# Weight-tile slot ring for the expert phase widened to twelve slots by reusing the adaLN staging and accumulator buffers

A Trainium2 kernel in Tile, reviewed for correctness before it was run.

## The reference

~~~python
import jax, jax.numpy as jnp
from jax import lax
import numpy as np
D_MODEL = 2048
BATCH = 1
SEQ = 256
DEPTH = 1
N_HEADS = 8
N_KV_HEADS = 2
HEAD_DIM = 128
ATTN_WIDTH = N_HEADS * HEAD_DIM
KV_WIDTH = N_KV_HEADS * HEAD_DIM
ROPE_THETA = 500000.0
ROPE_FRACTION = 4
IDX_HEADS = 16
IDX_DIM = 64
TOPK_MAX = 256
Q_BLOCK = 128
POOL_GROUPS = 4
POOL_WINDOWS = (2, 4, 8, 16)
POOL_WIDTH = D_MODEL - ATTN_WIDTH
POOL_GROUP_DIM = POOL_WIDTH // POOL_GROUPS
MIX_WIDTH = ATTN_WIDTH + POOL_WIDTH
N_EXPERT_GROUPS = 4
EXPERTS_PER_GROUP = 8
N_EXPERTS = N_EXPERT_GROUPS * EXPERTS_PER_GROUP
EXPERT_TOPK = 2
D_EXPERT = 512
NORM_EPS = 1e-6
PROJ_SPLITS = (ATTN_WIDTH, KV_WIDTH, KV_WIDTH, IDX_HEADS * IDX_DIM, IDX_DIM, IDX_HEADS, POOL_WIDTH)
PROJ_WIDTH = sum(PROJ_SPLITS)
kernel_name = "hymba_dsa_pool_hiermoe_adaln"
def rmsnorm(x, g):
    xf = x.astype(jnp.float32)
    y = xf * lax.rsqrt(jnp.mean(xf * xf, axis=-1, keepdims=True) + NORM_EPS)
    return y.astype(x.dtype) * g
def modulate(xn, shift, scale):
    return xn * (1.0 + scale[:, None, :]) + shift[:, None, :]
def rope_partial(x, pos):
    d = x.shape[-1]
    rd = d // ROPE_FRACTION
    half = rd // 2
    inv = jnp.float32(ROPE_THETA) ** (-(jnp.arange(half, dtype=jnp.float32) * 2.0) / rd)
    ang = pos[:, None] * inv[None, :]
    cos = jnp.cos(ang)[None, :, None, :]
    sin = jnp.sin(ang)[None, :, None, :]
    xr = x[..., :rd].astype(jnp.float32)
    x1, x2 = xr[..., :half], xr[..., half:]
    rot = jnp.concatenate([x1 * cos - x2 * sin, x2 * cos + x1 * sin], axis=-1).astype(x.dtype)
    return jnp.concatenate([rot, x[..., rd:]], axis=-1)
def dsa_attention(q, k, v, qi, ki, wi):
    B, S = q.shape[0], q.shape[1]
    n_sel = min(TOPK_MAX, S // 4)
    nb = S // Q_BLOCK
    rep = N_HEADS // N_KV_HEADS
    def to_blocks(a):
        return jnp.moveaxis(a.reshape((B, nb, Q_BLOCK) + a.shape[2:]), 1, 0)
    t_blocks = jnp.arange(S, dtype=jnp.int32).reshape(nb, Q_BLOCK)
    s_pos = jnp.arange(S, dtype=jnp.int32)
    b_ix = jnp.arange(B)[:, None, None]
    idx_scale = (IDX_DIM ** -0.5) * (IDX_HEADS ** -0.5)
    attn_scale = HEAD_DIM ** -0.5
    kif = ki.astype(jnp.float32)
    def one_block(args):
        qb, qib, wib, tb = args
        logits = jnp.einsum('bthd,bsd->bths', qib.astype(jnp.float32), kif)
        score = jnp.einsum('bths,bth->bts', jax.nn.relu(logits), wib.astype(jnp.float32)) * idx_scale
        causal = s_pos[None, :] <= tb[:, None]
        score = jnp.where(causal[None], score, -jnp.inf)
        _, sel = lax.top_k(score, n_sel)
        valid = sel <= tb[None, :, None]
        kg = k[b_ix, sel].astype(jnp.float32)
        vg = v[b_ix, sel].astype(jnp.float32)
        qg = qb.reshape(B, Q_BLOCK, N_KV_HEADS, rep, HEAD_DIM).astype(jnp.float32)
        s = jnp.einsum('btgrd,btkgd->btgrk', qg, kg) * attn_scale
        s = jnp.where(valid[:, :, None, None, :], s, -jnp.inf)
        p = jax.nn.softmax(s, axis=-1)
        o = jnp.einsum('btgrk,btkgd->btgrd', p, vg).astype(qb.dtype)
        return o.reshape(B, Q_BLOCK, ATTN_WIDTH)
    out = lax.map(one_block, (to_blocks(q), to_blocks(qi), to_blocks(wi), t_blocks))
    return jnp.moveaxis(out, 0, 1).reshape(B, S, ATTN_WIDTH)
def multiscale_pool(p, w_pool, pool_scale):
    B, S = p.shape[0], p.shape[1]
    pg = p.reshape(B, S, POOL_GROUPS, POOL_GROUP_DIM).astype(jnp.float32)
    cs = jnp.cumsum(pg, axis=1)
    cs_pad = jnp.pad(cs, ((0, 0), (1, 0), (0, 0), (0, 0)))
    win = jnp.array(POOL_WINDOWS, dtype=jnp.int32)
    t = jnp.arange(S, dtype=jnp.int32)[:, None]
    lo = jnp.maximum(t + 1 - win[None, :], 0)
    lag = cs_pad[:, lo, jnp.arange(POOL_GROUPS)[None, :], :]
    count = jnp.minimum(t + 1, win[None, :]).astype(jnp.float32)
    mixed = (cs - lag) / count[None, :, :, None] - pg
    y = jnp.einsum('bsgc,gcd->bsgd', mixed.astype(p.dtype), w_pool) * pool_scale
    return y.reshape(B, S, POOL_WIDTH)
def hier_moe(h, w_grp, w_exp, w1, w3, w2):
    B, S, D = h.shape
    ht = h.reshape(-1, D)
    pg = jax.nn.softmax((ht @ w_grp).astype(jnp.float32), axis=-1)
    g_sel = jnp.argmax(pg, axis=-1)
    p_g = jnp.max(pg, axis=-1)
    el = (ht @ w_exp).astype(jnp.float32).reshape(-1, N_EXPERT_GROUPS, EXPERTS_PER_GROUP)
    el_sel = jnp.take_along_axis(el, g_sel[:, None, None], axis=1)[:, 0]
    pe = jax.nn.softmax(el_sel, axis=-1)
    top_p, top_i = lax.top_k(pe, EXPERT_TOPK)
    top_w = top_p / jnp.sum(top_p, axis=-1, keepdims=True) * p_g[:, None]
    eid = g_sel[:, None] * EXPERTS_PER_GROUP + top_i
    combine = jnp.einsum('tke,tk->te', jax.nn.one_hot(eid, N_EXPERTS, dtype=jnp.float32), top_w)
    y = jnp.zeros((ht.shape[0], D), jnp.float32)
    for e in range(N_EXPERTS):
        a = jax.nn.silu(ht @ w1[e]) * (ht @ w3[e])
        y = y + combine[:, e:e + 1] * (a @ w2[e]).astype(jnp.float32)
    return y.astype(h.dtype).reshape(B, S, D)
def setup_inputs(seed: int = 0) -> dict:
    key = jax.random.key(seed)
    ks = jax.random.split(key, 20)
    f32 = jnp.float32
    L, D = DEPTH, D_MODEL
    nrm = lambda k, shape, s: jax.random.normal(k, shape, f32) * s
    return {
        "x": nrm(ks[0], (BATCH, SEQ, D), 1.0),
        "c": nrm(ks[1], (BATCH, D), 1.0),
        "w_ada": nrm(ks[2], (L, D, 6 * D), 0.5 * D ** -0.5),
        "b_ada": nrm(ks[3], (L, 6 * D), 0.02),
        "norm1_g": 1.0 + nrm(ks[4], (L, D), 0.02),
        "w_in": nrm(ks[5], (L, D, PROJ_WIDTH), D ** -0.5),
        "q_norm_g": 1.0 + nrm(ks[6], (L, HEAD_DIM), 0.02),
        "k_norm_g": 1.0 + nrm(ks[7], (L, HEAD_DIM), 0.02),
        "w_pool": nrm(ks[8], (L, POOL_GROUPS, POOL_GROUP_DIM, POOL_GROUP_DIM), POOL_GROUP_DIM ** -0.5),
        "pool_scale": 1.0 + nrm(ks[9], (L, POOL_GROUPS, POOL_GROUP_DIM), 0.02),
        "w_out": nrm(ks[10], (L, MIX_WIDTH, D), MIX_WIDTH ** -0.5),
        "norm2_g": 1.0 + nrm(ks[11], (L, D), 0.02),
        "w_grp": nrm(ks[12], (L, D, N_EXPERT_GROUPS), D ** -0.5),
        "w_exp": nrm(ks[13], (L, D, N_EXPERTS), D ** -0.5),
        "w1": nrm(ks[14], (L, N_EXPERTS, D, D_EXPERT), D ** -0.5),
        "w3": nrm(ks[15], (L, N_EXPERTS, D, D_EXPERT), D ** -0.5),
        "w2": nrm(ks[16], (L, N_EXPERTS, D_EXPERT, D), D_EXPERT ** -0.5),
    }
def reference(x, c, w_ada, b_ada, norm1_g, w_in, q_norm_g, k_norm_g, w_pool, pool_scale,
              w_out, norm2_g, w_grp, w_exp, w1, w3, w2):
    B, S, D = x.shape
    pos = jnp.arange(S, dtype=jnp.float32)
    offsets = [int(o) for o in np.cumsum(PROJ_SPLITS)[:-1]]
    for l in range(DEPTH):
        ada = jax.nn.silu(c) @ w_ada[l] + b_ada[l]
        sh1, sc1, gt1, sh2, sc2, gt2 = jnp.split(ada, 6, axis=-1)
        h = modulate(rmsnorm(x, norm1_g[l]), sh1, sc1)
        proj = h @ w_in[l]
        q, k, v, qi, ki, wi, p = jnp.split(proj, offsets, axis=-1)
        q = rope_partial(rmsnorm(q.reshape(B, S, N_HEADS, HEAD_DIM), q_norm_g[l]), pos)
        k = rope_partial(rmsnorm(k.reshape(B, S, N_KV_HEADS, HEAD_DIM), k_norm_g[l]), pos)
        v = v.reshape(B, S, N_KV_HEADS, HEAD_DIM)
        qi = rope_partial(qi.reshape(B, S, IDX_HEADS, IDX_DIM), pos)
        ki = rope_partial(ki.reshape(B, S, 1, IDX_DIM), pos)[:, :, 0]
        attn_out = dsa_attention(q, k, v, qi, ki, wi)
        pool_out = multiscale_pool(p, w_pool[l], pool_scale[l])
        mix = jnp.concatenate([attn_out, pool_out], axis=-1) @ w_out[l]
        x = x + gt1[:, None, :] * mix
        h2 = modulate(rmsnorm(x, norm2_g[l]), sh2, sc2)
        x = x + gt2[:, None, :] * hier_moe(h2, w_grp[l], w_exp[l], w1[l], w3[l], w2[l])
    return x
_drawn_inputs = setup_inputs
def setup_inputs(seed=0):
    import zlib
    import numpy as np
    out = dict(_drawn_inputs(seed))
    spreads = {}
    factors = {'norm1_g': 6.034, 'q_norm_g': 8.0, 'k_norm_g': 8.0, 'pool_scale': 6.636, 'norm2_g': 4.154}
    for name, (base, spread) in spreads.items():
        noise = np.random.default_rng([zlib.crc32(name.encode()), seed]).standard_normal(out[name].shape)
        drawn = base * np.exp(spread * noise) if base else spread * noise
        out[name] = __import__('jax').numpy.asarray(drawn.astype(out[name].dtype))
    for name, factor in factors.items():
        out[name] = (out[name] * factor).astype(out[name].dtype)
    return out
~~~

## The kernel before

This version passed the check below.

~~~python
from contextlib import ExitStack
import numpy as np
import concourse.bass as bass
import concourse.tile as tile
from concourse import mybir
from concourse._compat import with_exitstack
F32 = mybir.dt.float32
I32 = mybir.dt.int32
AF = mybir.ActivationFunctionType
ALU = mybir.AluOpType
AX = mybir.AxisListType.X
PSUM = bass.MemoryType.PSUM
P = 128
D = 2048
NT = 2
S = 256
KC = D // P
HD = 128
NH = 8
NKV = 2
IH = 16
IDD = 64
NSEL = 64
W_IDX = IH * IDD + IDD + IH
W_QKV = (NH + 2 * NKV) * HD
W_POOL = 1024
NG = 4
EPG = 8
NE = 32
DE = 512
CAP = 32
RB = 4
QE = 4
NQ = NE // QE
EPS = 1e-6
FILL = -1e30
MARK = -3e38
THRESH = -2e38
C_ID, C_TRI, C_ROPE, C_IOTA, C_DG, C_DE, C_END = 0, 128, 256, 352, 384, 388, 396
POOL_WINDOWS = (2, 4, 8, 16)
EDGE = 16
def shape_constants():
    p = np.arange(P)
    k = np.zeros((P, C_END), np.float32)
    k[:, C_ID:C_ID + P] = np.eye(P)
    k[:, C_TRI:C_TRI + P] = p[:, None] < p[None, :]
    off = C_ROPE
    for i in range(NT):
        pos = (p + i * P).astype(np.float32)
        for rd in (HD // 4, IDD // 4):
            half = rd // 2
            inv = np.float32(500000.0) ** (-(np.arange(half, dtype=np.float32) * np.float32(2.0)) / np.float32(rd))
            ang = pos[:, None] * inv[None, :].astype(np.float32)
            k[:, off:off + half] = np.cos(ang)
            k[:, off + half:off + rd] = np.sin(ang)
            off += rd
    k[:, C_IOTA:C_IOTA + CAP] = np.arange(CAP) + 1
    k[:, C_DG:C_DG + NG] = NG - np.arange(NG)
    k[:, C_DE:C_DE + EPG] = EPG - np.arange(EPG)
    band = np.zeros((P, 4, P + 2 * EDGE), np.float32)
    s = np.arange(S)[:, None]
    t = np.arange(S)[None, :]
    for g, w in enumerate(POOL_WINDOWS):
        a = np.where((s <= t) & (s > t - w), 1.0 / np.minimum(t + 1, w), 0.0) - (s == t)
        band[:, g, 0:P] = a[P:, P:]
        band[:, g, P:P + EDGE] = a[:P, :EDGE]
        band[:, g, P + EDGE:] = a[:P, P:P + EDGE]
    return k, band.reshape(P, 4 * (P + 2 * EDGE))
@with_exitstack
def layer_kernel(ctx: ExitStack, tc: tile.TileContext, x, c, w_ada, b_ada, norm1_g, w_in, q_norm_g,
                 k_norm_g, w_pool, pool_scale, w_out, norm2_g, w_grp, w_exp, w1, w3, w2,
                 kconst, kband, out):
    nc = tc.nc
    x, out = x[0], out[0]
    w_ada, b_ada, w_in, w_out = w_ada[0], b_ada[0], w_in[0], w_out[0]
    w_pool, w_grp, w_exp, w1, w3, w2 = w_pool[0], w_grp[0], w_exp[0], w1[0], w3[0], w2[0]
    one = ctx.enter_context(tc.tile_pool(name="one", bufs=1))
    wp = ctx.enter_context(tc.tile_pool(name="wp", bufs=4))
    fp = ctx.enter_context(tc.tile_pool(name="fp", bufs=3))
    rot = ctx.enter_context(tc.tile_pool(name="rot", bufs=2))
    ps1 = ctx.enter_context(tc.tile_pool(name="ps1", bufs=1, space=PSUM))
    ps2 = ctx.enter_context(tc.tile_pool(name="ps2", bufs=2, space=PSUM))
    def wtile(shape):
        return wp.tile(shape, F32, tag="w", name="w")
    FILL_SLOTS = [("f", fp)] * 3
    EARLY_SLOTS = FILL_SLOTS + [("acc", rot)] * 2
    LATE_SLOTS = FILL_SLOTS + [("Pp", one)]
    MOE_SLOTS = [(t, one) for t in ("Pq", "Pp", "H1")] + [("w", wp)] * 4 + [("H0", one)]
    FIRST_SLOTS = MOE_SLOTS + [("B8", one), ("acc", rot)] + [("f", fp)] * 3
    nslot = {}
    def slot(shape, ring):
        n = nslot.get(id(ring), 0)
        nslot[id(ring)] = n + 1
        tag, pool = ring[n % len(ring)]
        return pool.tile(shape, F32, tag=tag, name="w")
    def bank(shape, tag):
        return ps1.tile(shape, F32, tag=tag, name=tag, bufs={"mm": 2, "sm": 1, "fl": 1}[tag])
    def banks(shape):
        return ps2.tile(shape, F32, tag="b2", name="b2")
    def t2(shape=(P, 512)):
        return rot.tile(list(shape), F32, tag="t2", name="t2", bufs=4)
    def r4(shape):
        return rot.tile(shape, F32, tag="R4", name="r4", bufs=3)
    vec = one.tile([40, P], F32, name="vec")
    nc.sync.dma_start(vec[0:16], c[0].rearrange("(k p) -> k p", p=P))
    kc = one.tile([P, C_END], F32, name="kc")
    nc.sync.dma_start(kc, kconst)
    ident = kc[:, C_ID:C_ID + P]
    tri = kc[:, C_TRI:C_TRI + P]
    ones = one.tile([P, P], F32, name="ones")
    nc.vector.memset(ones, 1.0)
    neg = one.tile([P, P], F32, name="neg")
    nc.vector.tensor_scalar(neg, tri, FILL, None, op0=ALU.mult)
    xs = one.tile([P, NT, D], F32, tag="X", name="xs")
    for i in range(NT):
        nc.sync.dma_start(xs[:, i], x[i * P:(i + 1) * P])
    nc.sync.dma_start(vec[16:32], norm1_g[0].rearrange("(k p) -> k p", p=P))
    nc.sync.dma_start(vec[32:40], pool_scale[0].rearrange("g (k p) -> (g k) p", p=P))
    bvec = one.tile([32, P], F32, name="bvec")
    nc.sync.dma_start(bvec, b_ada[0:2 * D].rearrange("(k p) -> k p", p=P))
    cs = one.tile([16, P], F32, name="cs")
    nc.scalar.activation(cs, vec[0:16], AF.Silu)
    pt = bank([P, 256], "sm")
    nc.tensor.transpose(pt[:, 0:16], cs, ident[0:16, 0:16])
    sT = one.tile([P, KC], F32, name="sT")
    nc.vector.tensor_copy(sT, pt[:, 0:16])
    def ada_pieces(sec, c0, width, acc, ring):
        nk = 2048 // width
        def piece(q):
            w = slot([P, nk, width], ring)
            nc.sync.dma_start(
                w, w_ada[q * nk * P:(q + 1) * nk * P, sec * D + c0:sec * D + c0 + width].rearrange("(k p) n -> p k n", p=P))
            for kk in range(nk):
                k = q * nk + kk
                if k == 0:
                    nc.vector.tensor_scalar(acc, w[:, kk], sT[:, 0:1], None, op0=ALU.mult)
                else:
                    nc.vector.scalar_tensor_tensor(acc, w[:, kk], sT[:, k:k + 1], acc, op0=ALU.mult, op1=ALU.add)
        return [lambda q=q: piece(q) for q in range(KC // nk)]
    s1T = one.tile([P, KC], F32, name="s1T")
    sh1T = one.tile([P, KC], F32, name="sh1T")
    BLOCKS = [(0, 2), (2, 2), (4, 4), (8, 4), (12, 4)]
    bacc = one.tile([P, 2, 2, 512], F32, tag="B8", name="bacc")
    def block_ada(b):
        k0, nk = BLOCKS[b]
        acc = bacc[:, b % 2]
        width = nk * P
        ring = EARLY_SLOTS if b < 2 else FILL_SLOTS
        return ada_pieces(1, k0 * P, width, acc[:, 1, 0:width], ring) + ada_pieces(0, k0 * P, width, acc[:, 0, 0:width], ring)
    def block_scales(b):
        k0, nk = BLOCKS[b]
        acc = bacc[:, b % 2]
        pt = bank([P, 2, nk], "sm")
        for sec in (1, 0):
            for j in range(nk):
                nc.tensor.matmul(pt[:, sec, j:j + 1], lhsT=acc[:, sec, j * P:(j + 1) * P], rhs=ones[:, 0:1],
                                 start=True, stop=True)
        sl = slice(k0, k0 + nk)
        nc.vector.scalar_tensor_tensor(s1T[:, sl], pt[:, 1], 1.0, b1T[:, 16 + k0:16 + k0 + nk], op0=ALU.add, op1=ALU.add)
        nc.vector.tensor_mul(s1T[:, sl], s1T[:, sl], g1T[:, sl])
        nc.vector.tensor_add(sh1T[:, sl], pt[:, 0], b1T[:, k0:k0 + nk])
    pt = bank([P, 256], "sm")
    nc.tensor.transpose(pt[:, 0:40], vec, ident[0:40, 0:40])
    nc.tensor.transpose(pt[:, 64:96], bvec, ident[0:32, 0:32])
    vT = one.tile([P, 96], F32, name="vT")
    nc.vector.tensor_copy(vT[:, 0:40], pt[:, 0:40])
    nc.vector.tensor_copy(vT[:, 64:96], pt[:, 64:96])
    g1T, plT, b1T = vT[:, 16:32], vT[:, 32:40], vT[:, 64:96]
    vb2 = one.tile([12, 512], F32, name="vb2")
    nc.sync.dma_start(vb2[0:4], norm2_g[0].rearrange("(k n) -> k n", n=512))
    nc.sync.dma_start(vb2[4:12], b_ada[3 * D:5 * D].rearrange("(k n) -> k n", n=512))
    pt = bank([P, RB, 12], "sm")
    for r in range(RB):
        nc.tensor.transpose(pt[:, r], vb2.rearrange("k (q r) -> k r q", r=RB)[:, r], ident[0:12, 0:12])
    v2T = one.tile([P, 12, RB], F32, name="v2T")
    nc.vector.tensor_copy(v2T, pt.rearrange("p r k -> p k r"))
    def rms(ss, n, name):
        r = one.tile([P, ss.shape[1]], F32, name=name)
        nc.vector.tensor_scalar(r, ss, 1.0 / n, EPS, op0=ALU.mult, op1=ALU.add)
        nc.scalar.activation(r, r, AF.Sqrt)
        nc.vector.reciprocal(r, r)
        return r
    xn = one.tile([P, NT, D], F32, tag="N", name="xn")
    ss1 = one.tile([P, NT], F32, name="ss1")
    for i in range(NT):
        nc.scalar.activation(xn[:, i], xs[:, i], AF.Square, accum_out=ss1[:, i:i + 1])
        rs1 = rms(ss1[:, i:i + 1], D, f"rs1{i}")
        nc.scalar.activation(xn[:, i], xs[:, i], AF.Copy, scale=rs1)
    for piece in block_ada(0):
        piece()
    results = {}
    def gate_end(sec, acc, name):
        gt = one.tile([P, D], F32, tag="gate", name=name)
        for n in range(4):
            brow = t2([1, 512])
            nc.sync.dma_start(brow, b_ada[sec * D + n * 512:sec * D + (n + 1) * 512].unsqueeze(0))
            pt = bank([P, 512], "fl")
            nc.tensor.matmul(pt, lhsT=ones, rhs=acc[:, n * 512:(n + 1) * 512], start=True, stop=False)
            nc.tensor.matmul(pt, lhsT=ones[0:1], rhs=brow, start=False, stop=True)
            nc.scalar.copy(gt[:, n * 512:(n + 1) * 512], pt)
        results[name] = gt
    def vec_end(acc, bias, gain, name):
        av = acc.rearrange("p (k q r) -> p k r q", q=P, r=RB)
        pt = bank([P, KC], "fl")
        for k in range(KC):
            nc.tensor.matmul(pt[:, k:k + 1], lhsT=av[:, k // RB, k % RB], rhs=ones[:, 0:1], start=True, stop=True)
        v = one.tile([P, KC], F32, name=name)
        if gain is None:
            nc.vector.tensor_add(v, pt, bias)
        else:
            nc.vector.scalar_tensor_tensor(v, pt, 1.0, bias, op0=ALU.add, op1=ALU.add)
            nc.vector.tensor_mul(v, v, gain)
        results[name] = v
    fill_ring = list(FILL_SLOTS)
    def fill_steps():
        v2 = lambda j: v2T[:, 4 * j:4 * j + 4].rearrange("p k r -> p (k r)")
        for name, sec in (("gt1", 2), ("sc2T", 4), ("sh2T", 3), ("gt2", 5)):
            acc = rot.tile([P, D], F32, tag="acc", name="acc")
            yield from ada_pieces(sec, 0, D, acc, fill_ring)
            if sec == 5:
                results["gt2 sums"] = acc
            elif sec == 2:
                yield lambda: gate_end(sec, acc, name)
            elif sec == 4:
                yield lambda: vec_end(acc, v2(2), v2(0), name)
            else:
                yield lambda: vec_end(acc, v2(1), None, name)
    steps = fill_steps()
    def fill(n):
        for _ in range(n):
            step = next(steps, None)
            if step is not None:
                step()
    def rope(v, heads, half, i, off):
        cosb = kc[:, C_ROPE + i * 48 + off:C_ROPE + i * 48 + off + half][:, None, :].to_broadcast([P, heads, half])
        sinb = kc[:, C_ROPE + i * 48 + off + half:C_ROPE + i * 48 + off + 2 * half][:, None, :].to_broadcast([P, heads, half])
        a, bb = v[:, :, 0:half], v[:, :, half:2 * half]
        t = r4([P, 4, 17 * 8]) if heads * half <= 17 * 8 else r4([P, 4, 160])
        tv = [t[:, j, 0:heads * half].rearrange("p (h d) -> p h d", d=half) for j in range(4)]
        nc.vector.tensor_mul(tv[0], a, cosb)
        nc.vector.tensor_mul(tv[1], bb, sinb)
        nc.vector.tensor_mul(tv[2], bb, cosb)
        nc.vector.tensor_mul(tv[3], a, sinb)
        nc.vector.tensor_sub(a, tv[0], tv[1])
        nc.vector.tensor_add(bb, tv[2], tv[3])
    NPR = IH // 2
    NHK = NH + NKV
    sels = []
    def indexer():
        qiT = one.tile([P, NPR, S], F32, tag="B8", name="qiT")
        kiT = one.tile([P, S], F32, name="kiT")
        wis = one.tile([P, NT, IH], F32, name="wis")
        for i in range(NT):
            rope(pidx[:, i, 0:17 * IDD].rearrange("p (h d) -> p h d", d=IDD), 17, 8, i, 32)
            kid = t2([P, 2, IDD])
            nc.vector.tensor_copy(kid, pidx[:, i, 1024:1088][:, None, :].to_broadcast([P, 2, IDD]))
            nc.vector.tensor_scalar(wis[:, i], pidx[:, i, 1088:1104], 1.0 / 32.0, None, op0=ALU.mult)
            pk = bank([P, P], "sm")
            nc.tensor.transpose(pk, kid.rearrange("p a d -> p (a d)"), ident)
            nc.vector.tensor_copy(kiT[:, i * P:(i + 1) * P], pk)
            pt = banks([P, NPR, P])
            for pr in range(NPR):
                nc.tensor.transpose(pt[:, pr], pidx[:, i, pr * P:(pr + 1) * P], ident)
            nc.scalar.copy(qiT[:, :, i * P:(i + 1) * P], pt)
        for i in range(NT):
            n = P * (i + 1)
            score = rot.tile([P, S], F32, tag="score", name="score")
            sc = score[:, 0:n]
            for pp in range(NPR // 2):
                pl = banks([P, 2, 2, S])
                for u in range(2):
                    pr = pp * 2 + u
                    for hf in range(2):
                        nc.tensor.matmul(pl[:, hf, u, 0:n], lhsT=qiT[hf * 64:(hf + 1) * 64, pr, i * P:(i + 1) * P],
                                         rhs=kiT[hf * 64:(hf + 1) * 64, 0:n], start=True, stop=True)
                rl = r4([P, 2, 2, S])
                for hf in range(2):
                    nc.scalar.activation(rl[:, hf, :, 0:n], pl[:, hf, :, 0:n], AF.Relu)
                for u in range(2):
                    for hf in range(2):
                        h = (pp * 2 + u) * 2 + hf
                        if h == 0:
                            nc.vector.tensor_scalar(sc, rl[:, hf, u, 0:n], wis[:, i, 0:1], None, op0=ALU.mult)
                        else:
                            nc.vector.scalar_tensor_tensor(sc, rl[:, hf, u, 0:n], wis[:, i, h:h + 1], sc, op0=ALU.mult, op1=ALU.add)
            nc.vector.tensor_add(score[:, i * P:n], score[:, i * P:n], neg)
            m8 = rot.tile([P, 8], F32, tag="m8", name="m8")
            for r in range(NSEL // 8):
                nc.vector.max(out=m8, in_=sc)
                nc.vector.match_replace(out=sc, in_to_replace=m8, in_values=sc, imm_value=MARK)
            nc.vector.tensor_scalar(sc, sc, THRESH, FILL, op0=ALU.is_gt, op1=ALU.mult)
            nc.vector.tensor_tensor(score[:, i * P:n], score[:, i * P:n], neg, op=ALU.min)
            sels.append(score)
    qkT = {}
    def norm_qk():
        qkg = one.tile([P, 2, HD], F32, name="qkg")
        nc.sync.dma_start(qkg[:, 0], q_norm_g.to_broadcast([P, HD]))
        nc.sync.dma_start(qkg[:, 1], k_norm_g.to_broadcast([P, HD]))
        qT = one.tile([P, NH, S], F32, tag="Pi", name="qT")
        kT = one.tile([P, NKV, S], F32, name="kT")
        for i in range(NT):
            qk = pqkv[:, i, 0:NHK * HD]
            ssq = one.tile([P, NHK], F32, name=f"ssq{i}")
            sq = r4([P, HD])
            for h in range(NHK):
                nc.scalar.activation(sq, qk[:, h * HD:(h + 1) * HD], AF.Square, accum_out=ssq[:, h:h + 1])
            rq = rms(ssq, HD, f"rq{i}")
            for h in range(NHK):
                v = pqkv[:, i, h * HD:(h + 1) * HD]
                nc.vector.scalar_tensor_tensor(v, v, rq[:, h:h + 1], qkg[:, 0 if h < NH else 1], op0=ALU.mult, op1=ALU.mult)
            rope(qk.rearrange("p (h d) -> p h d", d=HD), NHK, 16, i, 0)
            pt = banks([P, NH, P])
            for h in range(NH):
                nc.tensor.transpose(pt[:, h], pqkv[:, i, h * HD:(h + 1) * HD], ident)
            nc.scalar.copy(qT[:, :, i * P:(i + 1) * P], pt)
            pk = bank([P, NKV, P], "sm")
            for g in range(NKV):
                nc.tensor.transpose(pk[:, g], pqkv[:, i, (NH + g) * HD:(NH + g + 1) * HD], ident)
            nc.scalar.copy(kT[:, :, i * P:(i + 1) * P], pk)
        qkT["q"], qkT["k"] = qT, kT
    hTs = [one.tile([P, KC // 2, S], F32, tag=f"H{h}", name="hT") for h in range(2)]
    pidx = one.tile([P, NT, W_IDX], F32, tag="Pi", name="pidx")
    pqkv = one.tile([P, NT, W_QKV], F32, tag="Pq", name="pqkv")
    ppool = one.tile([P, NT, W_POOL], F32, tag="Pp", name="ppool")
    parts = []
    for t, base, width in ((pidx, W_QKV, W_IDX), (pqkv, 0, W_QKV), (ppool, W_QKV + W_IDX, W_POOL)):
        for c0 in range(0, width, 512):
            parts.append((t, base + c0, c0, min(512, width - c0)))
    for b, (k0, nk) in enumerate(BLOCKS):
        block_scales(b)
        pt = banks([P, 4, S])
        for j in range(nk):
            for i in range(NT):
                nc.tensor.transpose(pt[:, j, i * P:(i + 1) * P], xn[:, i, (k0 + j) * P:(k0 + j + 1) * P], ident)
        for j in range(nk):
            k = k0 + j
            nc.scalar.activation(hTs[k // 8][:, k % 8], pt[:, j], AF.Identity, scale=s1T[:, k:k + 1], bias=sh1T[:, k:k + 1])
        nxt = block_ada(b + 1) if b + 1 < len(BLOCKS) else []
        for pi, (dst, wc, c0, width) in enumerate(parts):
            w = wtile([P, nk, width])
            nc.sync.dma_start(w, w_in[k0 * P:(k0 + nk) * P, wc:wc + width].rearrange("(k p) n -> p k n", p=P))
            for i in range(NT):
                po = bank([P, 512], "mm")
                for j in range(nk):
                    k = k0 + j
                    nc.tensor.matmul(po[:, :width], lhsT=hTs[k // 8][:, k % 8, i * P:(i + 1) * P], rhs=w[:, j],
                                     start=(j == 0), stop=(j == nk - 1))
                d = dst[:, i, c0:c0 + width]
                if b == 0:
                    nc.scalar.copy(d, po[:, :width])
                else:
                    nc.vector.tensor_add(d, d, po[:, :width])
            if nxt:
                nxt.pop(0)()
            if b == 2 and pi % 4 == 3:
                fill(1)
            if b == 3 and pi % 2 == 1:
                fill(1)
            if b == 4:
                fill(2 if pi < 4 else 1)
                if pi == 2:
                    indexer()
                if pi == 5:
                    norm_qk()
    mixA = one.tile([P, KC // 2, S], F32, tag="H0", name="mixA")
    spare = one.tile([P, 2, 2048], F32, tag="N", name="spare")
    REP = NH // NKV
    scale = HD ** -0.5
    qT, kT = qkT["q"], qkT["k"]
    def probs(i, g):
        n = P * (i + 1)
        pl = banks([P, REP, S])
        for r in range(REP):
            nc.tensor.matmul(pl[:, r, 0:n], lhsT=qT[:, g * REP + r, i * P:(i + 1) * P], rhs=kT[:, g, 0:n],
                             start=True, stop=True)
        lg = r4([P, REP, S])
        nc.vector.scalar_tensor_tensor(lg[:, :, 0:n], pl[:, :, 0:n], scale,
                                       sels[i][:, 0:n][:, None, :].to_broadcast([P, REP, n]), op0=ALU.mult, op1=ALU.add)
        mx = rot.tile([P, REP], F32, tag="mx", name="mx")
        nc.vector.reduce_max(mx, lg[:, :, 0:n], axis=AX)
        nc.vector.tensor_scalar(mx, mx, -1.0, None, op0=ALU.mult)
        sm = rot.tile([P, REP], F32, tag="sm", name="sm")
        for r in range(REP):
            nc.scalar.activation(lg[:, r, 0:n], lg[:, r, 0:n], AF.Exp, bias=mx[:, r:r + 1], accum_out=sm[:, r:r + 1])
        nc.vector.reciprocal(sm, sm)
        for r in range(REP):
            nc.scalar.activation(lg[:, r, 0:n], lg[:, r, 0:n], AF.Copy, scale=sm[:, r:r + 1])
        return lg
    def weigh(i, g, lg):
        pT = spare[:, 1, g * 1024:(g + 1) * 1024].rearrange("p (s r t) -> p s r t", s=NT, r=REP)
        pb = banks([P, NT, REP, P])
        for st in range(i + 1):
            for r in range(REP):
                nc.tensor.transpose(pb[:, st, r], lg[:, r, st * P:(st + 1) * P], ident)
        nc.scalar.copy(pT[:, 0:i + 1], pb[:, 0:i + 1])
        po = bank([P, REP, P], "sm")
        for st in range(i + 1):
            nc.tensor.matmul(po, lhsT=pqkv[:, st, (NHK + g) * HD:(NHK + g + 1) * HD], rhs=pT[:, st],
                             start=(st == 0), stop=(st == i))
        nc.scalar.copy(mixA[:, g * REP:(g + 1) * REP, i * P:(i + 1) * P], po)
    pend = []
    for i in range(NT):
        for g in range(NKV):
            pend.append((i, g, probs(i, g)))
            if len(pend) > 2:
                weigh(*pend.pop(0))
    for args in pend:
        weigh(*args)
    band = wtile([P, 4, P + 2 * EDGE])
    nc.sync.dma_start(band, kband.rearrange("p (g t) -> p g t", g=4))
    wpl = wtile([P, NG, 2, 256])
    nc.sync.dma_start(wpl, w_pool.rearrange("g (k p) d -> p g k d", p=P))
    mixP = one.tile([P, KC // 2, S], F32, tag="H1", name="mixP")
    mxd = spare[:, 0].rearrange("p (c t) -> p c t", c=8)
    for g in range(NG):
        pm = bank([P, 2, S], "mm")
        for u in range(2):
            cc = g * 2 + u
            lo, hi = ppool[:, 0, cc * P:(cc + 1) * P], ppool[:, 1, cc * P:(cc + 1) * P]
            nc.tensor.matmul(pm[:, u, 0:EDGE], lhsT=lo, rhs=band[:, g, P:P + EDGE], start=True, stop=True)
            nc.tensor.matmul(pm[:, u, EDGE:P], lhsT=lo, rhs=band[:, g, EDGE:P], start=True, stop=True)
            nc.tensor.matmul(pm[:, u, P:S], lhsT=hi, rhs=band[:, g, 0:P], start=True, stop=False)
            nc.tensor.matmul(pm[:, u, P:P + EDGE], lhsT=lo, rhs=band[:, g, P + EDGE:], start=False, stop=True)
        nc.scalar.copy(mxd[:, g * 2:(g + 1) * 2], pm)
    for g in range(NG):
        py = bank([P, 2, S], "mm")
        for dd in range(2):
            for k in range(2):
                nc.tensor.matmul(py[:, dd], lhsT=wpl[:, g, k, dd * P:(dd + 1) * P], rhs=mxd[:, g * 2 + k],
                                 start=(k == 0), stop=(k == 1))
        for dd in range(2):
            j = g * 2 + dd
            nc.scalar.activation(mixP[:, j], py[:, dd], AF.Copy, scale=plT[:, j:j + 1])
    def out_proj(mix, k0, label, after=None):
        for n in range(4):
            ws = []
            for q in range(2):
                w = wtile([P, 4, 512])
                r0 = (k0 + q * 4) * P
                nc.sync.dma_start(w, w_out[r0:r0 + 512, n * 512:(n + 1) * 512].rearrange("(k p) n -> p k n", p=P))
                ws.append(w)
            for i in range(NT):
                po = bank([P, 512], "mm")
                for k in range(8):
                    nc.tensor.matmul(po, lhsT=mix[:, k, i * P:(i + 1) * P], rhs=ws[k // 4][:, k % 4],
                                     start=(k == 0), stop=(k == 7))
                xv = xs[:, i, n * 512:(n + 1) * 512]
                t = t2()
                nc.vector.tensor_mul(t, po, results["gt1"][:, n * 512:(n + 1) * 512])
                nc.vector.tensor_add(xv, xv, t)
            if after is not None:
                after(n)
            fill(3)
    wr = one.tile([P, KC // RB, RB, 36], F32, name="wr")
    for k in range(KC // RB):
        nc.sync.dma_start(wr[:, k, :, 0:NE], w_exp.rearrange("(k p r) e -> k p r e", p=P, r=RB)[k])
        nc.sync.dma_start(wr[:, k, :, NE:36], w_grp.rearrange("(k p r) e -> k p r e", p=P, r=RB)[k])
    out_proj(mixP, 8, "wo_pool")
    fill(14)
    fill_ring[:] = LATE_SLOTS
    sc2T = results["sc2T"]
    ss2 = one.tile([P, NT, 4], F32, name="ss2")
    lr = one.tile([P, NT, 36], F32, name="lr")
    brt = one.tile([P, 36], F32, name="brt")
    x1c = one.tile([P, NT, KC // RB, RB, P], F32, tag="N", name="x1c")
    def route_block(n):
        if n == 3:
            while "sh2T" not in results:
                fill(1)
            sh2T = results["sh2T"]
            pb = bank([P, 36], "sm")
            for k in range(KC):
                nc.tensor.matmul(pb, lhsT=sh2T[:, k:k + 1].to_broadcast([P, P]), rhs=wr[:, k // RB, k % RB],
                                 start=(k == 0), stop=(k == KC - 1))
            nc.vector.tensor_copy(brt, pb)
        for i in range(NT):
            t = t2()
            nc.scalar.activation(t, xs[:, i, n * 512:(n + 1) * 512], AF.Square, accum_out=ss2[:, i, n:n + 1])
        xv = xs[:, :, n * 512:(n + 1) * 512].rearrange("p i (q r) -> p i r q", q=P, r=RB)
        for i in range(NT):
            nc.scalar.copy(x1c[:, i, n], xv[:, i])
        pt = banks([P, 4, S])
        for u in range(4):
            for i in range(NT):
                nc.tensor.transpose(pt[:, u, i * P:(i + 1) * P], xv[:, i, u], ident)
        h = r4([P, 4, S])
        for u in range(4):
            k = n * 4 + u
            if u % 2:
                nc.vector.tensor_scalar(h[:, u], pt[:, u], sc2T[:, k:k + 1], None, op0=ALU.mult)
            else:
                nc.scalar.activation(h[:, u], pt[:, u], AF.Copy, scale=sc2T[:, k:k + 1])
        pl = bank([P, NT, 36], "sm")
        for i in range(NT):
            for u in range(4):
                k = n * 4 + u
                nc.tensor.matmul(pl[:, i], lhsT=h[:, u, i * P:(i + 1) * P], rhs=wr[:, k // RB, k % RB],
                                 start=(u == 0), stop=(u == 3))
        if n == 0:
            nc.vector.tensor_copy(lr, pl)
        else:
            nc.vector.tensor_add(lr, lr, pl)
    out_proj(mixA, 0, "wo_attn", route_block)
    ssr = one.tile([P, NT], F32, name="ssr")
    nc.vector.reduce_sum(ssr, ss2, axis=AX)
    rs2 = rms(ssr, D, "rs2")
    for i in range(NT):
        nc.vector.scalar_tensor_tensor(lr[:, i], lr[:, i], rs2[:, i:i + 1], brt, op0=ALU.mult, op1=ALU.add)
    def small(name, *shape):
        return one.tile([P, NT, *shape], F32, name=name)
    def bc(ap, *shape):
        return ap.to_broadcast([P, NT, *shape])
    def first_of(src, top, n, desc, name):
        o, u = small(name + "o", n), small(name + "u", 1)
        nc.vector.tensor_tensor(o, src, bc(top, n), op=ALU.is_equal)
        nc.vector.tensor_mul(o, o, bc(desc[:, None, :], n))
        nc.vector.reduce_max(u, o, axis=AX)
        nc.vector.tensor_tensor(o, o, bc(u, n), op=ALU.is_equal)
        return o
    def softmax(src, n, name):
        m, e, r = small(name + "m", 1), small(name + "e", n), small(name + "r", 1)
        nc.vector.reduce_max(m, src, axis=AX)
        nc.vector.tensor_sub(e, src, bc(m, n))
        nc.scalar.activation(e, e, AF.Exp)
        nc.vector.reduce_sum(r, e, axis=AX)
        nc.vector.reciprocal(r, r)
        nc.vector.tensor_mul(e, e, bc(r, n))
        return e
    dg, de = kc[:, C_DG:C_DG + NG], kc[:, C_DE:C_DE + EPG]
    pg = softmax(lr[:, :, NE:36], NG, "pg")
    p_g = small("p_g", 1)
    nc.vector.reduce_max(p_g, pg, axis=AX)
    gone = first_of(pg, p_g, NG, dg, "fg")
    gb = bc(gone[:, :, :, None], NG, EPG)
    els = small("els", NG, EPG)
    nc.vector.tensor_mul(els, lr[:, :, 0:NE].rearrange("p i (g e) -> p i g e", g=NG), gb)
    el = small("el", EPG)
    nc.vector.reduce_sum(el, els.rearrange("p i g e -> p i e g"), axis=AX)
    pe = softmax(el, EPG, "pe")
    m1, m2 = small("m1", 1), small("m2", 1)
    nc.vector.reduce_max(m1, pe, axis=AX)
    o1 = first_of(pe, m1, EPG, de, "f1")
    pe2 = small("pe2", EPG)
    nc.vector.scalar_tensor_tensor(pe2, o1, -4.0, pe, op0=ALU.mult, op1=ALU.add)
    nc.vector.reduce_max(m2, pe2, axis=AX)
    o2 = first_of(pe2, m2, EPG, de, "f2")
    mem8, mem = small("mem8", EPG), small("mem", NG, EPG)
    nc.vector.tensor_add(mem8, o1, o2)
    nc.vector.tensor_mul(mem, bc(mem8[:, :, None, :], NG, EPG), gb)
    memf = mem.rearrange("p i g e -> p i (g e)")
    pr = bank([P, 3, NE], "sm")
    nc.tensor.matmul(pr[:, 0], lhsT=tri, rhs=memf[:, 0], start=True, stop=True)
    nc.tensor.matmul(pr[:, 1], lhsT=ones, rhs=memf[:, 0], start=True, stop=False)
    nc.tensor.matmul(pr[:, 1], lhsT=tri, rhs=memf[:, 1], start=False, stop=True)
    nc.tensor.matmul(pr[:, 2], lhsT=ones, rhs=memf[:, 0], start=True, stop=False)
    nc.tensor.matmul(pr[:, 2], lhsT=ones, rhs=memf[:, 1], start=False, stop=True)
    pos = small("pos", NE)
    nc.vector.scalar_tensor_tensor(pos, pr[:, 0:2], 1.0, memf, op0=ALU.add, op1=ALU.mult)
    ws, c8, t8 = small("ws", 1), small("c8", EPG), small("t8", EPG)
    nc.vector.tensor_add(ws, m1, m2)
    nc.vector.reciprocal(ws, ws)
    nc.vector.tensor_mul(ws, ws, p_g)
    nc.vector.tensor_mul(m1, m1, ws)
    nc.vector.tensor_mul(m2, m2, ws)
    nc.vector.tensor_mul(c8, o1, bc(m1, EPG))
    nc.vector.tensor_mul(t8, o2, bc(m2, EPG))
    nc.vector.tensor_add(c8, c8, t8)
    cmb = small("cmb", NG, EPG)
    nc.vector.tensor_mul(cmb, bc(c8[:, :, None, :], NG, EPG), gb)
    cmb = cmb.rearrange("p i g e -> p i (g e)")
    over = small("over", NE)
    nc.vector.scalar_tensor_tensor(over, pr[:, 0:2], float(CAP), cmb, op0=ALU.is_ge, op1=ALU.mult)
    most = one.tile([P, 1], F32, name="most")
    nc.vector.reduce_max(most, pr[:, 2], axis=AX)
    mosti = one.tile([P, 1], I32, name="mosti")
    nc.vector.tensor_copy(mosti, most)
    first = list(FIRST_SLOTS)
    sh2T = results["sh2T"]
    def moe_w(shape):
        if first:
            return slot(shape, [first.pop(0)])
        return slot(shape, MOE_SLOTS)
    iota = kc[:, C_IOTA:C_IOTA + CAP]
    QS = QE * CAP
    def gather(e0):
        gq = rot.tile([P, NT, QE, CAP], F32, tag="gq", name="gq")
        gw = t2([P, NT, QE, CAP])
        nc.vector.tensor_tensor(gq, bc(iota[:, None, None, :], QE, CAP), bc(pos[:, :, e0:e0 + QE, None], QE, CAP), op=ALU.is_equal)
        nc.vector.tensor_mul(gw, gq, bc(cmb[:, :, e0:e0 + QE, None], QE, CAP))
        for i in range(NT):
            nc.vector.tensor_scalar(gq[:, i], gq[:, i], rs2[:, i:i + 1], None, op0=ALU.mult)
        xg = one.tile([P, KC, QS], F32, tag="B8" if e0 // QE % 2 else "Pi", name="xg")
        for kq in range(2):
            px = banks([P, 8, QS])
            for u in range(8):
                k = kq * 8 + u
                for i in range(NT):
                    nc.tensor.matmul(px[:, u], lhsT=x1c[:, i, k // RB, k % RB],
                                     rhs=gq[:, i].rearrange("p e s -> p (e s)"), start=(i == 0), stop=(i == NT - 1))
            for u in range(8):
                k = kq * 8 + u
                nc.vector.tensor_scalar(xg[:, k], px[:, u], sc2T[:, k:k + 1], sh2T[:, k:k + 1], op0=ALU.mult, op1=ALU.add)
        pt = bank([P, NT, P], "sm")
        for i in range(NT):
            nc.tensor.transpose(pt[:, i], gw[:, i].rearrange("p e s -> p (e s)"), ident)
        gwT = rot.tile([P, NT, P], F32, tag="gwT", name="gwT")
        nc.vector.tensor_copy(gwT, pt)
        return xg, gwT
    def hidden(e0, xg):
        hs = [bank([P, DE], "mm") for _ in range(2)]
        for kb in range(KC // RB):
            for wx, h in ((w1, hs[0]), (w3, hs[1])):
                ws = []
                for e in range(QE):
                    w = moe_w([P, RB, DE])
                    nc.sync.dma_start(w, wx[e0 + e, kb * RB * P:(kb + 1) * RB * P, :].rearrange("(p r) n -> p r n", r=RB))
                    ws.append(w)
                for r in range(RB):
                    k = kb * RB + r
                    for e in range(QE):
                        nc.tensor.matmul(h[e * CAP:(e + 1) * CAP, :], lhsT=xg[:, k, e * CAP:(e + 1) * CAP], rhs=ws[e][:, r],
                                         start=(k == 0), stop=(k == KC - 1), skip_group_check=True,
                                         tile_position=(0, e * CAP))
        a = t2()
        nc.scalar.activation(a, hs[0], AF.Silu)
        nc.vector.tensor_mul(a, a, hs[1])
        return a
    def turned(a):
        pa = bank([P, 4, P], "sm")
        for f in range(4):
            nc.tensor.transpose(pa[:, f], a[:, f * P:(f + 1) * P], ident)
        aT = t2([P, 4, P])
        nc.vector.tensor_copy(aT, pa)
        return aT
    def combine(py, c0, m, gwT, store):
        gt2 = results["gt2"]
        y = t2()
        nc.vector.tensor_mul(y[:, 0:m], py, gt2[:, c0:c0 + m])
        for i in range(NT):
            pz = bank([P, 512], "mm")
            nc.tensor.matmul(pz[:, 0:m], lhsT=gwT[:, i], rhs=y[:, 0:m], start=True, stop=True)
            xv = xs[:, i, c0:c0 + m]
            nc.vector.tensor_add(xv, xv, pz[:, 0:m])
        if store:
            nc.scalar.dma_start(out[:, c0:c0 + m].rearrange("(i p) n -> p i n", p=P), xs[:, :, c0:c0 + m])
    def down(e0, aT, gwT):
        py = [banks([P, 1024]) for _ in range(2)]
        for f in range(4):
            ws = []
            for e in range(QE):
                w = moe_w([P, D])
                nc.sync.dma_start(w, w2[e0 + e, f * P:(f + 1) * P, :])
                ws.append(w)
            for n in range(4):
                for e in range(QE):
                    nc.tensor.matmul(py[n // 2][e * CAP:(e + 1) * CAP, (n % 2) * 512:(n % 2 + 1) * 512],
                                     lhsT=aT[:, f, e * CAP:(e + 1) * CAP], rhs=ws[e][:, n * 512:(n + 1) * 512],
                                     start=(f == 0), stop=(f == 3), skip_group_check=True,
                                     tile_position=(0, e * CAP))
        for n in range(4):
            combine(py[n // 2][:, (n % 2) * 512:(n % 2 + 1) * 512], n * 512, 512, gwT, False)
    def down_last(e0, aT, gwT):
        for c0, width in ((0, 1024), (1024, 512), (1536, 256), (1792, 256)):
            py = banks([P, width])
            for f in range(4):
                ws = []
                ne = min(QE, 2048 // width)
                for e in range(0, QE, ne):
                    w = moe_w([P, ne, width])
                    nc.sync.dma_start(w, w2[e0 + e:e0 + e + ne, f * P:(f + 1) * P, c0:c0 + width].rearrange("e p n -> p e n"))
                    ws += [w[:, u] for u in range(ne)]
                for n in range(0, width, 512):
                    nw = slice(n, min(n + 512, width))
                    for e in range(QE):
                        nc.tensor.matmul(py[e * CAP:(e + 1) * CAP, nw], lhsT=aT[:, f, e * CAP:(e + 1) * CAP],
                                         rhs=ws[e][:, nw], start=(f == 0), stop=(f == 3), skip_group_check=True,
                                         tile_position=(0, e * CAP))
            for n in range(0, width, 512):
                m = min(512, width)
                combine(py[:, n:n + m], c0 + n, m, gwT, True)
    def overflow():
        gt2 = results["gt2"]
        h2 = []
        for hf in range(2):
            h2T = slot([P, 8, S], FILL_SLOTS)
            x1n = wtile([P, NT, 8, P])
            for i in range(NT):
                nc.vector.tensor_scalar(x1n[:, i], x1c[:, i, hf * 2:hf * 2 + 2].rearrange("p k r q -> p (k r) q"), rs2[:, i:i + 1], None, op0=ALU.mult)
            for kq in range(2):
                pt = banks([P, 4, S])
                for u in range(4):
                    for i in range(NT):
                        nc.tensor.transpose(pt[:, u, i * P:(i + 1) * P], x1n[:, i, kq * 4 + u], ident)
                for u in range(4):
                    k = hf * 8 + kq * 4 + u
                    nc.scalar.activation(h2T[:, kq * 4 + u], pt[:, u], AF.Identity, scale=sc2T[:, k:k + 1], bias=sh2T[:, k:k + 1])
            h2.append(h2T)
        with tc.For_i(0, NE, 1) as ev:
            cw = rot.tile([P, NT], F32, tag="cw", name="cw")
            for i in range(NT):
                nc.vector.tensor_copy(cw[:, i:i + 1], over[:, i, bass.ds(ev, 1)])
            at = r4([P, 4, S])
            for i in range(NT):
                hs = [bank([P, DE], "mm") for _ in range(2)]
                for wx, h in ((w1, hs[0]), (w3, hs[1])):
                    for kq in range(4):
                        w = wtile([P, RB, DE])
                        nc.sync.dma_start(w, wx[bass.ds(ev, 1), kq * 512:(kq + 1) * 512, :].rearrange("o (p r) n -> p (o r) n", r=RB))
                        for u in range(4):
                            k = kq * 4 + u
                            nc.tensor.matmul(h, lhsT=h2[k // 8][:, k % 8, i * P:(i + 1) * P], rhs=w[:, u],
                                             start=(k == 0), stop=(k == KC - 1))
                a = t2()
                nc.scalar.activation(a, hs[0], AF.Silu)
                nc.vector.tensor_mul(a, a, hs[1])
                pa = bank([P, 4, P], "sm")
                for f in range(4):
                    nc.tensor.transpose(pa[:, f], a[:, f * P:(f + 1) * P], ident)
                nc.vector.tensor_copy(at[:, :, i * P:(i + 1) * P], pa)
            for n in range(4):
                w = wtile([P, 4, 512])
                nc.sync.dma_start(w, w2[bass.ds(ev, 1), :, n * 512:(n + 1) * 512].rearrange("o (k p) n -> p (o k) n", p=P))
                for i in range(NT):
                    py = bank([P, 512], "sm")
                    for f in range(4):
                        nc.tensor.matmul(py, lhsT=at[:, f, i * P:(i + 1) * P], rhs=w[:, f], start=(f == 0), stop=(f == 3))
                    y = t2()
                    nc.vector.scalar_tensor_tensor(y, py, cw[:, i:i + 1], gt2[:, n * 512:(n + 1) * 512], op0=ALU.mult, op1=ALU.mult)
                    xv = xs[:, i, n * 512:(n + 1) * 512]
                    nc.vector.tensor_add(xv, xv, y)
    xg, gwT = gather(0)
    fill(100)
    for q in range(NQ):
        a = hidden(q * QE, xg)
        if q == 0:
            gate_end(5, results["gt2 sums"], "gt2")
        held = gwT
        if q + 1 < NQ:
            xg, gwT = gather((q + 1) * QE)
            down(q * QE, turned(a), held)
        else:
            down_last(q * QE, turned(a), held)
    rv = nc.values_load(mosti[0:1, 0:1], min_val=0, max_val=S)
    with tc.If(rv > CAP):
        overflow()
        for i in range(NT):
            nc.sync.dma_start(out[i * P:(i + 1) * P], xs[:, i])
_INS = ['x', 'c', 'w_ada', 'b_ada', 'norm1_g', 'w_in', 'q_norm_g', 'k_norm_g', 'w_pool', 'pool_scale',
        'w_out', 'norm2_g', 'w_grp', 'w_exp', 'w1', 'w3', 'w2']
_OUTS = [((1, 256, 2048), 'float32')]
def kernel(**inputs):
    import numpy as _np
    import concourse.bacc as _bacc
    import concourse.tile as _tile
    from concourse import mybir as _mybir
    from concourse.bass_utils import run_bass_kernel_spmd as _run
    nc = _bacc.Bacc("TRN2", target_bir_lowering=False, num_devices=1)
    arrays, args = {}, []
    consts = shape_constants()
    for name, a in [(n, _np.ascontiguousarray(inputs[n])) for n in _INS] + [("kconst", consts[0]), ("kband", consts[1])]:
        arrays[f"in_{name}_dram"] = a
        args.append(nc.dram_tensor(f"in_{name}_dram", a.shape, _mybir.dt.from_np(a.dtype), kind="ExternalInput").ap())
    for i, (shape, dtype) in enumerate(_OUTS):
        dt = _mybir.dt.from_np(_np.dtype(dtype))
        args.append(nc.dram_tensor(f"out_{i}_dram", shape, dt, kind="ExternalOutput").ap())
    with _tile.TileContext(nc, schedule_with_timeline_sim=True) as tc:
        layer_kernel(tc, *args)
    r = _run(nc, [arrays], core_ids=[0])
    got = tuple(r.results[0][f"out_{i}_dram"] for i in range(len(_OUTS)))
    return got[0]
~~~

## The change

In the expert phase, weight tiles stream through a ring of SBUF slots borrowed from buffers whose earlier contents are dead. The change adds the three `f` staging slots and one `acc` slot to the steady ring, so twelve weight tiles of 8 KiB per partition can be in flight instead of eight. The opening list keeps its thirteen entries by taking `MOE_SLOTS[:8]` before `B8`, `acc` and the three `f` slots. The deeper prefetch should keep the weight DMAs running through the gather, transpose and combine work between expert quads.

~~~diff
--- before.py
+++ after.py
@@ -84,10 +84,10 @@
         return wp.tile(shape, F32, tag="w", name="w")
     FILL_SLOTS = [("f", fp)] * 3
     EARLY_SLOTS = FILL_SLOTS + [("acc", rot)] * 2
     LATE_SLOTS = FILL_SLOTS + [("Pp", one)]
-    MOE_SLOTS = [(t, one) for t in ("Pq", "Pp", "H1")] + [("w", wp)] * 4 + [("H0", one)]
-    FIRST_SLOTS = MOE_SLOTS + [("B8", one), ("acc", rot)] + [("f", fp)] * 3
+    MOE_SLOTS = [(t, one) for t in ("Pq", "Pp", "H1")] + [("w", wp)] * 4 + [("H0", one)] + [("f", fp)] * 3 + [("acc", rot)]
+    FIRST_SLOTS = MOE_SLOTS[:8] + [("B8", one), ("acc", rot)] + [("f", fp)] * 3
     nslot = {}
     def slot(shape, ring):
         n = nslot.get(id(ring), 0)
         nslot[id(ring)] = n + 1
~~~

## The check

The check is the build for the chip, then a run in the instruction-level simulator with its race detector on. The run must end, and the outputs must be finite and agree with the reference within bounds. The ways it can end:

A. it passes
B. a data race: two accesses to the same memory (SBUF, PSUM or DRAM) that nothing orders, a PSUM bank conflict among them
C. a semaphore race: a wait that different increments can meet, or an increment or clear that is not ordered with a wait and can change what the wait sees
D. deadlock or hang: instructions wait on each other for ever, whether the build finds the cycle, the simulator stops, or the run times out
E. NaN or inf turns up in an output or on the way
F. wrong values: finite, but they differ from the reference by more than the check allows
G. a read of memory that was never written or still holds another tile's data, or an access out of bounds
H. the build refuses the kernel: no space, an operand or instruction that the hardware rules do not allow, or a check of the builder such as low-precision accumulation
I. the chip stops the program with an error

## The review, before the run

The arithmetic, operands and engine choices are untouched. Only the tag and pool behind each `moe_w` tile change, so the risk lies in slot lifetimes.

**Opening list.** `MOE_SLOTS[:8]` is Pq, Pp, H1, four `w`, H0. `FIRST_SLOTS` therefore has the same 13 entries in the same order as before. `slot(shape, [first.pop(0)])` uses a temporary list whose `id` may recur, but its length is 1, so the index is always 0. `MOE_SLOTS` stays alive, so its counter is its own and starts at 0.

**Sizes.** Every `moe_w` shape holds at most 2048 floats: `[P, RB, DE]`, `[P, D]`, and `[P, ne, width]` with `ne = min(QE, 2048 // width)`. The `f` and `acc` tiles were already 2048 floats. No tag or buffer count is added, so SBUF use is unchanged.

**The `acc` tag, the place that deserves the least trust.** It has two slots.
- The sums for gt2 (`results["gt2 sums"] = acc`) stay live in one until `gate_end(5, ...)`, which the code places after `hidden(0)`.
- `hidden(0)` makes 4×2×4 = 32 `moe_w` calls. Call 10 is the opening `acc` tile (kb=1, w1, e=1). Ring calls begin at 14, so the ring's twelfth entry, `acc`, is call 25 (kb=3, w1, e=0), still before `gate_end`.
- Call 25 must take the slot of call 10, which the kb=1 matmuls release.
- If slots were handed out in strict rotation, call 25 would want the slot of the gt2 sums. `gate_end` needs `brow` from tag `t2`, first written after `a = t2()` of `hidden(0)`, so that would be a cycle.

Rotation is ruled out by the version that passed. `a` of `hidden(0)` is followed by four `brow` tiles in the four-slot `t2` tag. The fourth would need the slot of `a`. But `a` is freed only by `turned(a)`, whose `sm` bank follows the `sm` bank of `gather(1)`, which needs `gw`, a later `t2` tile. Rotation would have deadlocked there. Slots come from a free pool, so call 25 takes the slot that call 10 left.

The next `acc` tile is call 37, inside `down(0)` (f=1, e=0), after `gate_end` in code. Call 25's slot is free after kb=3. No cycle remains.

**The `f` tag.** `fill(100)` runs before the expert loop, so all staging tiles precede the weights in code order. Calls 11–13 use the three slots first. Ring calls 22–24 reuse them after the kb=1 and early kb=2 work. Three ring entries against three buffers never hold more than three live tiles.

**Tiles needed together.** A group needs four weights at once. The ring has twelve distinct slots, so no four consecutive calls repeat one. At the 13-to-ring boundary, calls 13–16 are f, Pq, Pp, H1, also distinct.

**Overflow branch.** `h2T = slot([P, 8, S], FILL_SLOTS)` takes two `f` tiles inside the `If`. The last weights in `f` are read by matmuls of `down_last`, which need nothing from the branch. The `w` tag already had this pattern.

**Ordering of reuse.** A weight DMA into a reused slot waits for the release of the earlier tile, which depends on all its accessors: DVE for staging, PE for weights and for the gate sums. Tile emits these waits, so no hand-made semaphore count can go wrong.

**Uninitialised reads.** Each weight tile is wholly written by one `nc.sync.dma_start` before its matmuls. A smaller 256-wide tile is read only within its own shape.

**PSUM and numerics.** Banks, `start`/`stop` flags and `tile_position` are unchanged. The order of accumulation is the same.

**`B8` and `Pi`.** `xg` still alternates between them. The steady ring contains neither, and the single opening `B8` weight is released before `xg` of the second quad needs it.

Chances: A 93%, B 1%, C 0.5%, D 3.5%, E 0.3%, F 0.7%, G 0.5%, H 0.4%, I 0.1%.
Forecast: A.

## The result

The version passed the check. It also gave the right result on a Trainium2 chip.

## An earlier try

An earlier version of this change deadlocked:

~~~text
DeadlockException: Deadlock detected!
Tile fl_2434 (needed by I-2435, InstMatmult from kernel.py::198) is waiting for a slot of tag 'fl' (without tag= or offset=, a tile's tag is its name) of pool 'ps1' (bufs=1); all of that tag's slots are held by fl_2428.
Tile gq_3242 (needed by I-3244, InstTensorTensor from kernel.py::588) is waiting for a slot of tag 'gq' (without tag= or offset=, a tile's tag is its name) of pool 'rot' (bufs=2); all of that tag's slots are held by gq_2450, gq_2846.
Tile w_2376 (needed by I-2377, InstDMACopy from kernel.py::616) is waiting for a slot of tag 'acc' of pool 'rot' (bufs=2); all of that tag's slots are held by acc_1954, w_2374.
Tile w_2551 (needed by I-2552, InstDMACopy from kernel.py::652) is waiting for a slot of tag 'Pq' of pool 'one' (bufs=1); all of that tag's slots are held by w_2378.
Tile w_2569 (needed by I-2570, InstDMACopy from kernel.py::652) is waiting for a slot of tag 'Pp' of pool 'one' (bufs=1); all of that tag's slots are held by w_2380.
Tile w_2597 (needed by I-2598, InstDMACopy from kernel.py::652) is waiting for a slot of tag 'H0' of pool 'one' (bufs=1); all of that tag's slots are held by w_2523.
[cut]
~~~

From that version to this one:

~~~diff
--- before.py
+++ after.py
@@ -85,7 +85,7 @@
     FILL_SLOTS = [("f", fp)] * 3
     EARLY_SLOTS = FILL_SLOTS + [("acc", rot)] * 2
     LATE_SLOTS = FILL_SLOTS + [("Pp", one)]
-    MOE_SLOTS = [(t, one) for t in ("Pq", "Pp", "H1")] + [("w", wp)] * 4 + [("H0", one)] + [("f", fp)] * 3 + [("acc", rot)] * 2
+    MOE_SLOTS = [(t, one) for t in ("Pq", "Pp", "H1")] + [("w", wp)] * 4 + [("H0", one)] + [("f", fp)] * 3 + [("acc", rot)]
     FIRST_SLOTS = MOE_SLOTS[:8] + [("B8", one), ("acc", rot)] + [("f", fp)] * 3
     nslot = {}
     def slot(shape, ring):
~~~

## Why

**The `acc` tag decides it.** It has two buffers in `rot`. One holds the gt2 sums, kept by `results["gt2 sums"] = acc` and last read by `gate_end(5, results["gt2 sums"], "gt2")`, which the code places after `hidden(0)`. Until then the weights have one `acc` slot.

`hidden(0)` makes 32 `moe_w` calls, eight per `kb`. Call 10 is the opening `acc` tile (kb=1). The ring starts at call 14, so its twelfth entry, `acc`, is call 25 (kb=3, w1, e=0). It takes the slot that call 10 left after kb=1. Call 26 wraps to `Pq`, released after kb=1 by call 14. All of kb=3 can therefore load, `a = t2()` is written, and `gate_end` follows. The next `acc` call is 37, in `down(0)`.

**The earlier try shows the slip.** It had `[("acc", rot)] * 2`, so calls 25 and 26 were both `acc`. The numbers confirm the place:
- A weight tile and its DMA take two numbers. w_2374, w_2376, w_2378 (`Pq`) and w_2380 (`Pp`) match calls 25 to 28.
- From 2382 come 16 matmuls, four tiles with their DMAs (8 numbers) and 16 matmuls, ending at 2421. Then `a` and its two instructions take 2422–2424, `gt` 2425, the first `brow` and its DMA 2426–2427, and `pt` is fl_2428.
- Each `gate_end` trip takes six numbers, so fl_2434 and I-2435 belong to n=1, and gq_2450 opens `gather(1)`.

In code order, acc_1954 is filled first, then come w_2374, w_2376, `a`, and the `gate_end` trips. w_2376 waits while acc_1954 and w_2374 hold both slots. w_2374 cannot be released: its matmuls for r=1 to 3 come after e=1's at r=0 in the same bank, and that one needs w_2376.

acc_1954 still has to be read by the later `gate_end` trips. I-2435 waits for the only `fl` bank, held by fl_2428. Trip n=0 had evidently begun early, since fl_2428 has its slot. Its second matmul needs `brow`, a `t2` tile first written after `a`. The first write of `a` reads `hs[0]`, so it needs the w1 half of kb=3, hence w_2376. That closes the cycle.

The printed waits for w_2551, w_2569 and w_2597 belong to `down(0)`, later in code. They are consequences.

**Free pool, not rotation.** w_2374 held a slot beside acc_1954, so call 25 did receive the slot that call 10 left. One `acc` entry relies on exactly this.

**Other reuse.** The `f` entries are calls 22–24 after 11–13: three entries, three buffers, the first set released after kb=1. `fill(100)` puts the last staging tiles before the expert loop in code. `MOE_SLOTS[:8]` keeps the opening list as it was. A weight DMA into a reused slot waits for all accessors of the former tile. Shapes stay within 2048 floats, and PSUM use and accumulation order are untouched.

**Not settled.** The `brow` link is read from the code and the rule of first writes in code order; the list shown is cut and prints no `t2` line. Whether `overflow()` executed on these inputs is not shown. Two `acc` entries with `gate_end` moved before `hidden(0)` were not run. No timing is shown.

## On a chip

The version also gave the right result on a Trainium2 chip, by the stated result, so the path taken there was exercised and came out right. A simulator pass alone would have left open the chip's real DMA timing. Whether the overflow branch ran on the chip is not shown.

## The review in hindsight

The forecast was right, and the deciding step was counting the calls: "Ring calls begin at 14, so the ring's twelfth entry, `acc`, is call 25 (kb=3, w1, e=0), still before `gate_end`." It also named the live gt2 sums and the return path through `brow` and `a = t2()`. That is the cycle the earlier try fell into.

Its proof that slots come from a free pool was indirect, through the `t2` tag of the passing version. The earlier try's message confirms it directly, with w_2374 and acc_1954 both holding `acc` slots.

Two lines are loose rather than wrong. "Calls 11–13" are all kb=1 calls, so "early kb=2 work" is not needed to free the `f` slots. The line "The ring has twelve distinct slots, so no four consecutive calls repeat one" compares ring entries only with each other. The earlier ring's thirteen slots were distinct too and still deadlocked, because one was held by a tile outside the ring. The review had that tile counted in its `acc` paragraph, so the conclusion stands.

## What to carry to other kernels

When a ring of tiles borrows a tag, count the tag's buffers minus those still held by tiles outside the ring, up to the last reader of each such tile in code order. Number the calls, an opening list included, and see whether more of them must hold that tag at once than the count allows before the outside tile's last reader can run. Follow that reader's own needs, including single-buffer banks and tags whose first writes come in code order: in the earlier try they led back to the waiting load.
